# A change to a kernel

A Trainium2 kernel in Tile. Each change is traced through the code before it is run; then its result is given, and at the end why.

## The inputs

From the reference program:

~~~python
D_MODEL = 1024
BATCH = 1
SEQ = 512
DEPTH = 1
CTX_LEN = 256
GRID_W = 64
RET_W = D_MODEL // 2
RET_HEADS = 4
RET_HEAD_DIM = RET_W // RET_HEADS
FOURIER_W = D_MODEL - RET_W
FOURIER_GROUPS = 4
FOURIER_GROUP_DIM = FOURIER_W // FOURIER_GROUPS
MIX_W = RET_W + FOURIER_W
IN_W = 4 * RET_W + FOURIER_W
D_FF = ((8 * D_MODEL // 3 + 127) // 128) * 128
CONV_WIDTH = 3
CHUNK = 128
ROPE_BASE = 10000.0
NORM_EPS = 1e-6
N_MOD = 6
CONV_WIDTH_2 = D_MODEL // 2
CONV_KERNEL = 31
N_HEADS = 8
HEAD_DIM = 64
ATT_WIDTH = N_HEADS * HEAD_DIM
N_BRANCH = 2
D_FF_2 = -(-8 * D_MODEL // (3 * 256)) * 256
IN_COLS = 2 * CONV_WIDTH_2 + 3 * ATT_WIDTH + N_BRANCH * D_MODEL
Q_BLOCK = 128
EPS = 1e-6
_drawn_inputs = setup_inputs
def setup_inputs(seed=0):
    out = dict(first_inputs(seed))
    for name, value in second_inputs(seed + 1).items():
        if name != "x":
            out[name + "_2"] = value
    return out
def setup_inputs(seed=0):
    import zlib
    import numpy as np
    out = dict(_drawn_inputs(seed))
    spreads = {}
    factors = {'conv_b': 5.012,
     'pre_mix_g_2': 5.974,
     'post_mix_g_2': 6.766,
     'pre_ffn_g_2': 16.84,
     'post_ffn_g_2': 29.122,
     'conv_b_2': 8.0,
     'conv_ln_g_2': 29.369,
     'conv_ln_b_2': 28.141}
    for name, (base, spread) in spreads.items():
        noise = np.random.default_rng([zlib.crc32(name.encode()), seed]).standard_normal(out[name].shape)
        drawn = base * np.exp(spread * noise) if base else spread * noise
        out[name] = __import__('jax').numpy.asarray(drawn.astype(out[name].dtype))
    for name, factor in factors.items():
        out[name] = (out[name] * factor).astype(out[name].dtype)
    return out
~~~

## The kernel

This version passes the check below. Parts that the changes do not touch are left out, as marked.

~~~python
import math
import numpy as np
import concourse.bass as bass
import concourse.tile as tile
from concourse import mybir
F32 = mybir.dt.float32
F32R = mybir.dt.float32r
BF16 = mybir.dt.bfloat16
AF = mybir.ActivationFunctionType
ALU = mybir.AluOpType
AX = mybir.AxisListType
P = 128
SEQ, D, CTX = 512, 1024, 256
D_FF = 2816
CK = 31
# ... lines 16 to 22 stand in the diff
PRE = 0
SLOTS = {3: 2, 4: 2, 5: 2, 6: 2, 7: 2, 8: 2}
AH = (1, 0, 2)
FINE = 2
SEGS = (4, 4, 4, 4, 6)
AFTER = (1, 1, 1, 1, 5)
WAIT = (3, 3, 3, 3)
EXTRA = lambda full: {[n for n, e in enumerate(full) if e[3] == k][3] for k in ('out','wo')}
ADA_A, ADA_B = 6, 3
def constants():
    f = np.float32
    c = {}
    c["ident"] = np.eye(P, dtype=f)
    i = np.arange(P)
    lower = (i[:, None] >= i[None, :]).astype(f)
    c["tri"] = np.concatenate([-lower, lower], axis=1)
    m, q = i[:, None], i[None, :]
    c["dpos"] = np.concatenate(
        [np.maximum(q - m, 0), np.maximum(m - q, 0), np.broadcast_to(q + 1, (P, P)), np.broadcast_to(P - q, (P, P))],
        axis=1,
    ).astype(f)
    c["ppos"] = np.stack([127 - i, i, 255 - i, 127 - i, i, 128 + i, 0 * i + 128, 0 * i], axis=1).astype(f)
    t = np.arange(SEQ)
    freqs = (f(10000.0) ** (-np.arange(32, dtype=f) / f(32))).astype(f)
    ang = np.concatenate(
        [(t // 64).astype(f)[:, None] * freqs, (t % 64).astype(f)[:, None] * freqs], axis=1
    ).astype(f)
    cos, sin = np.cos(ang).astype(f), np.sin(ang).astype(f)
    c["rope"] = np.ascontiguousarray(np.concatenate([cos, sin], axis=1))
    tt = t.astype(np.int64)
    kc, ks = np.arange(257), np.arange(1, 256)
    angc = 2 * np.pi * ((tt[:, None] * kc[None]) % SEQ) / SEQ
    angs = 2 * np.pi * ((tt[:, None] * ks[None]) % SEQ) / SEQ
    c["dft_l"] = (np.concatenate([np.cos(angc), np.sin(angs)], axis=1) / np.sqrt(SEQ)).astype(f)
    ae = 2 * np.pi * ((i[:, None] * i[None]) % P) / P
    c["dft_d"] = (np.concatenate([np.cos(ae), np.sin(ae)], axis=1) / np.sqrt(P)).astype(f)
    return c
class Kernel:
    def __init__(self, nc, tc, d, sb, cpool, psp, dram):
# ... lines 62 to 69 stand in the diff
    def ps(self, shape=(P, 512)):
        return self.psp.tile(list(shape), F32, tag="ps", name=self.nm("ps"))
    def t2(self, shape=(P, 512), dt=F32):
        return self.sb.tile(list(shape), dt, tag="t2", bufs=8, name=self.nm("t2"))
    def s8(self, shape, dt=F32):
        return self.sb.tile(list(shape), dt, tag="s8", bufs=10, name=self.nm("s8"))
    def sm(self, shape, dt=F32):
        return self.sb.tile(list(shape), dt, tag="sm", bufs=8, name=self.nm("sm"))
# ... lines 78 to 81 left out
        return self.cp.tile(list(shape), dt, tag=n, name=n, bufs=1)
    def mm3(self, out, lh, ll, rh, rl, start, stop):
        mm = self.nc.tensor.matmul
        mm(out, lh, rh, start=start, stop=False)
        mm(out, ll, rh, start=False, stop=False)
        mm(out, lh, rl, start=False, stop=stop)
# ... lines 88 to 97 stand in the diff
        if wait == 0:
            self._advance(item)
        return item
    def _advance(self, item):
        while item[0] <= 0:
# ... lines 103 to 105 left out
            else:
                w = next(item[1], None)
            if w is None:
                item[0] = None
                self.live.remove(item)
# ... lines 111 to 121 stand in the diff
                self._advance(item)
    def finish(self, *items):
        while any(i[0] is not None for i in items):
            self.tick()
    def flush_background(self):
        for steps in (self.bg, self.bg2):
            while steps:
                steps.pop(0)()
    def dense(self, out, parts):
        n, cost = len(parts), 0
        for i, (lh, ll, rh, rl) in enumerate(parts):
            self.mm3(out, lh, ll, rh, rl, i == 0, i == n - 1)
            cost += out.shape[-1]
            if cost >= 2048:
                cost = 0
                self.tick()
    def set_stream(self, order, ahead=2):
        self.order, self.ready, self.pos, self.done, self.ahead = order, {}, 0, 0, ahead
    def _emit(self, i):
        nc = self.nc
        kind, src, shape, extra = self.order[i]
        raw = self.sb.tile([P, 2048], F32, tag="raw", bufs=2, name=self.nm("raw"))
        rv = raw.rearrange("p (a b) -> p a b", a=shape[0])
        if kind == "w2":
            rv = raw.rearrange("p (a t b) -> p a t b", a=shape[0], t=2)
            for t in range(2):
                nc.sync.dma_start(out=rv[:, :, t, :], in_=src[t])
        else:
            nc.sync.dma_start(out=rv, in_=src)
        if kind == "ada":
            extra(raw)
            return
        if i in self.extra:
            hi, lo = self.s8([P, 2048], F32R), self.s8([P, 2048], F32R)
        else:
            hi = self.sb.tile([P, 2048], F32R, tag="wh", bufs=3, name=self.nm("wh"))
            lo = self.sb.tile([P, 2048], F32R, tag="wl", bufs=3, name=self.nm("wl"))
# ... lines 159 to 165 stand in the diff
            lo.rearrange("p (a b) -> p a b", a=a),
        )
    def chunk(self, key, ahead=None):
        while self.order[self.pos][0] == "ada":
            if self.done <= self.pos:
                self._emit(self.pos)
                self.done = self.pos + 1
            self.pos += 1
        i = self.pos
        assert self.order[i][3] == key, (self.order[i][3], key)
        self.pos += 1
        self.prefetch(self.ahead if ahead is None else ahead)
        return self.ready.pop(i)
    def prefetch(self, want):
        j = i = self.pos - 1
        while j < len(self.order):
# ... lines 182 to 185 left out
            if j >= self.done:
                self._emit(j)
                self.done = j + 1
            j += 1
    def ada_block(self, w, b, sv, col, kind, dst, mul_):
        nc = self.nc
        st = {}
        def step(raw, c):
            r = raw.rearrange("p (j f) -> p j f", j=2)
            if c == 0:
                st["acc"] = self.sb.tile([P, 1024], F32, tag="adaacc", bufs=1, name=self.nm("adaacc"))
                nc.gpsimd.memset(st["acc"], 0.0)
                nc.gpsimd.dma_start(out=st["acc"][0:1, :], in_=b[:, col : col + 1024])
                st["dst"] = dst()
                st["mul"] = mul_() if kind == "G" else None
                if kind == "G":
                    nc.gpsimd.dma_start(out=st["dst"], in_=st["mul"][0].partition_broadcast(P))
            acc = st["acc"]
            for jj in range(2):
                j = 2 * c + jj
                nc.vector.scalar_tensor_tensor(acc, r[:, jj], sv[:, j : j + 1], acc, op0=ALU.mult, op1=ALU.add)
            if c < 3:
                return
# ... lines 209 to 220 stand in the diff
                    nc.tensor.matmul(pg, self.ones, lo, start=False, stop=True)
# ... lines 222 to 238 stand in the diff
            for c in range(4)
        ]
    def square(self, src, ss, i, n):
        nc = self.nc
        junk = self.sb.tile([P, 512], BF16, tag="junk", bufs=1, name=self.nm("junk"))
        nc.scalar.activation(junk[:, : src.shape[-1]], src, AF.Square, accum_out=ss[:, 1 + i : 2 + i])
# ... lines 245 to 249 left out
    def power(self, ss):
        r = self.sm([P, 1])
        self.nc.gpsimd.tensor_tensor(r, ss[:, 0:1], self.mhalf, op=ALU.pow)
        return r
    def rstd(self, srcs, n):
        ss = self.sm([P, 4])
        for i, s in enumerate(srcs):
            self.square(s, ss, i, n)
        return self.power(ss)
    def post_norm(self, yG, ss, xt):
        r = self.power(ss)
        for hf in range(2):
            sl = slice(hf * 512, hf * 512 + 512)
            self.nc.vector.scalar_tensor_tensor(xt[:, sl], yG[hf], r, xt[:, sl], op0=ALU.mult, op1=ALU.add)
    def pre_norm(self, xt, tt, A, B, hh, hl, wait):
# ... lines 265 to 267 left out
        for hf in range(2):
            xn = self.t2()
            nc.vector.tensor_scalar(xn, xt[:, hf * 512 : hf * 512 + 512], r, None, op0=ALU.mult)
            xns.append(xn)
        yield wait
        for hf in range(2):
            xn = xns[hf]
            ps = self.ps()
            for q in range(4):
                nc.tensor.transpose(ps[:, q * P : q * P + P], xn[:, q * P : q * P + P], self.ident)
            h = xn
            for q in range(4):
                k = hf * 4 + q
                sl = slice(q * P, q * P + P)
                if hf == 0:
                    nc.scalar.activation(h[:, sl], ps[:, sl], AF.Identity, scale=A[:, k : k + 1], bias=B[:, k : k + 1])
                else:
                    nc.vector.tensor_scalar(
                        h[:, sl], ps[:, sl], A[:, k : k + 1], B[:, k : k + 1], op0=ALU.mult, op1=ALU.add
                    )
            hv = h.rearrange("p (k t) -> p k t", k=4)
            ks = slice(hf * 4, hf * 4 + 4)
            ts = slice(tt * P, tt * P + P)
            self.split(hv, hh[:, ks, ts], hl[:, ks, ts], eng="act")
    def load_x(self, src):
        self.x = [self.s8([P, 2, D]) for _ in range(2)]
        for i in range(2):
            self.nc.gpsimd.dma_start(
                out=self.x[i], in_=src[i * 256 : i * 256 + 256, :].rearrange("(t p) c -> p t c", p=P))
    def xt(self, tt):
        return self.x[tt // 2][:, tt % 2, :]
    def new_h(self):
        self.hh = self.sb.tile([P, 8, 512], F32R, tag="hh", bufs=1, name=self.nm("hh"))
        self.hl = self.sb.tile([P, 8, 512], F32R, tag="hl", bufs=1, name=self.nm("hl"))
    def columns(self, parts, eng):
        nc = self.nc
        n = sum(r for _, r, _ in parts)
        rows = self.t2([P, P])
        at = 0
        for name, r, src in parts:
            eng.dma_start(out=rows[at : at + r, :], in_=src)
            at += r
        yield 6
        ps = self.ps()
        nc.tensor.transpose(ps[:, :n], rows[:n, :], self.ident[:n, :n])
        t = self.const([P, n], name="cols")
        nc.vector.tensor_copy(t, ps[:, :n])
        at = 0
        for name, r, _ in parts:
            self.cols[name] = t[:, at : at + r]
            at += r
    def rows_of(self, name, lo=None, hi=None):
# ... lines 320 to 322 left out
        if lo is not None:
            ap = ap[:, lo:hi]
        return ap.rearrange("o (r p) -> (o r) p", p=P)
    def build(self):
        nc, d = self.nc, self.d
        self.cols = {}
        self.ident = self.const([P, P], name="ident")
        x0 = [self.s8([P, 2, D]) for _ in range(2)]
        xc = self.s8([P, 2, D])
# ... lines 332 to 336 left out
        self.onesf = self.const([P, P], name="onesf")
        nc.gpsimd.memset(self.onesf, 1.0)
        self.ones = self.const([P, P], F32R, name="ones")
# ... lines 340 to 347 left out
        def ada_load(k2):
            out = []
            for base in (1024, 0):
                if k2 % 2 == 0:
                    raw = self.s8([P, 8, 256])
                else:
                    raw = self.sb.tile([P, 8, 256], F32, tag="raw", bufs=2, name=self.nm("raw"))
# ... lines 355 to 358 left out
        def ada_mm(k2, raws):
            ps = self.ps()
            for n, raw in enumerate(raws):
# ... lines 362 to 366 left out
                hi = self.sb.tile([P, 8, 256], F32R, tag="wh", bufs=3, name=self.nm("wh"))
                lo = self.sb.tile([P, 8, 256], F32R, tag="wl", bufs=3, name=self.nm("wl"))
# ... lines 369 to 408 left out
        def norm_in(xt, tt, ctx):
            r = self.rstd([xt[:, 0:512], xt[:, 512:1024]], D)
            for hf in range(2):
# ... lines 412 to 416 left out
                pv = ps.rearrange("p (k t) -> p k t", k=4)
                ts = slice(tt * P, tt * P + P)
                dst = xnTc[:, hf * 4 : hf * 4 + 4, ts] if ctx else xnT[hf][:, :, ts]
# ... lines 420 to 423 left out
        for tt in range(2):
# ... lines 425 to 427 left out
        for tt in range(2, 4):
            norm_in(x0[tt // 2][:, tt % 2, :], tt, False)
        self.new_h()
        hh, hl = self.hh, self.hl
# ... lines 432 to 434 left out
        def modulate0(k, ctx):
            h = self.t2([P, 256 if ctx else 512])
            src = xnTc[:, k, :] if ctx else xnT[k // 4][:, k % 4, :]
# ... lines 438 to 443 left out
        def ada_tr(k2, pa):
# ... lines 445 to 452 left out
            ks = slice(2 * k2, 2 * k2 + 2)
# ... lines 454 to 456 left out
            nc.vector.scalar_tensor_tensor(A0[:, ks], A0[:, ks], 1.0, gb, op0=ALU.add, op1=ALU.mult)
            bb = cols["bada"][:, ks].unsqueeze(2).to_broadcast([P, 2, 2])
            nc.vector.tensor_tensor(B0[:, ks], m[:, 2:4], bb, op=ALU.add)
        acc = [None] * 6
        wks = [wk, None]
        def keys(ks, which):
            for k in ks:
                if k == 4 and wks[1] is None:
                    wks[1] = self.chunk("k")
                wh, wl = wks[k // 4]
                for a in which:
                    if acc[a] is None:
                        acc[a] = self.ps()
                    ts = slice((a % 4) * P, (a % 4) * P + P)
                    lh, ll = (hh, hl) if a < 4 else (hch, hcl)
                    self.mm3(acc[a], lh[:, k, ts], ll[:, k, ts], wh[:, k % 4, :], wl[:, k % 4, :], k == 0, k == 7)
        LAT, CT = (0, 1, 2, 3), (4, 5)
        for k2 in range(4):
            ks = (2 * k2, 2 * k2 + 1)
            if k2 == 2:
                self.rows = self.s8([P, 2, 1024])
            pa = pas[k2] if k2 < len(pas) else ada_mm(k2, raws[k2])
            if k2 < 3 and len(raws) == k2 + 1:
                raws.append(ada_load(k2 + 1))
# ... lines 481 to 483 left out
            for k in ks:
# ... lines 485 to 491 left out
            for k in ks:
# ... lines 493 to 496 left out
        self.mixer1(hh, hl, hch, hcl, acc)
# ... lines 498 to 500 left out
    def late_columns(self):
        ro, g = self.rows_of, self.nc.gpsimd
        cwv = ro("conv_w")
        for parts in (
# ... lines 505 to 510 left out
        ):
            self.spawn(self.columns(parts, g))
    def make_stream(self):
        d, vec, cols = self.d, self.vec, self.cols
        def b512(w, k0, c0):
            return w.rearrange("(k p) f -> p k f", p=P)[:, k0 : k0 + 4, c0 : c0 + 512]
# ... lines 517 to 524 left out
        w_in2, w_o2 = d["w_in_2"][0], d["w_o_2"][0]
        wfi, wfo = d["w_ffn_in_2"][0], d["w_ffn_out_2"][0]
        order = []
        def add(kind, src, shape, key):
            order.append((kind, src, shape, key))
        for nm_, c0 in (("k", 512), ("v", 1024), ("f", 2048)):
            for c in range(2):
                add("w", b512(w_in, 4 * c, c0), (4, 512), nm_)
        add("w", d["dft_l"].rearrange("(k p) f -> p k f", p=P), (4, 512), "dft")
        for nm_, c0 in (("q", 0), ("g", 1536)):
            for c in range(2):
                add("w", b512(w_in, 4 * c, c0), (4, 512), nm_)
        for hf in range(2):
            for c in (1, 0):
                add("w", b512(w_out, 4 * c, hf * 512), (4, 512), "out")
        self.segs = []
        i = 0
        for n in SEGS:
            self.segs.append(list(range(i, i + n)))
            i += n
        def ffn_order(wu, wd):
            for s, seg in enumerate(self.segs):
                for j, t in enumerate(seg):
                    add("w2", apair(wu, t * P, D_FF + t * P), (8, 256), "up")
                    if s > 0 and j == self.down_after(s):
                        for t2_ in self.segs[s - 1][::2]:
                            add("w", b1024(wd, t2_), (2, 1024), "down")
            for t2_ in self.segs[-1][::2]:
                add("w", b1024(wd, t2_), (2, 1024), "down")
# ... lines 554 to 565 stand in the diff
                add("w", a256(w_in2, 3584 + j * 256), (8, 256), s_)
            elif s_[:2] == "yc":
                add("w", b512(d["w_conv_out_2"][0], 0, j * 512), (4, 512), s_)
            else:
                add("w", b512(d["w_att_out_2"][0], 0, j * 512), (4, 512), s_)
        for hf in range(2):
            for c in range(2):
                add("w", b512(w_o2, 4 * c, hf * 512), (4, 512), "wo")
# ... lines 574 to 582 left out
        ad += one(4096, "A", const(vec["Af"]), col("gf1")) + one(3072, "B", const(vec["Bf"]), None)
        ad += one(5120, "G", Gf, const(d["g_ffn_post"]))
        ad += two(1024, "A", const(vec["A1"]), col("g12")) + two(0, "B", const(vec["B1"]), None)
        ad += two(4096, "A", const(vec["A2"]), col("g22")) + two(3072, "B", const(vec["B2"]), None)
        ad += two(2048, "G", Ga, const(d["post_mix_g_2"]))
        last = two(5120, "G", Gf, const(d["post_ffn_g_2"]))
        ffn2 = [n for n, e in enumerate(order) if e[3] == "up"][22]
        keys_ = [e[3] for e in order]
        out0, up0, u0 = keys_.index("out"), keys_.index("up"), keys_.index("u")
        slots = dict(SLOTS)
        first, end = up0 + ADA_A, u0 - ADA_B
        for i in range(24):
# ... lines 595 to 601 stand in the diff
            full.append(e)
            for _ in range(slots.get(n, 0)):
                full.append(ad.pop(0))
        self.set_stream(full)
        self.extra = EXTRA(full)
        kk = [e[3] if e[0] != "ada" else None for e in full]
        n2 = [n for n, k in enumerate(kk) if k == "wo"][-1]
# ... lines 609 to 615 stand in the diff
    def mixer1(self, hh, hl, hch, hcl, acc):
        nc, d, cols = self.nc, self.d, self.cols
        dec = self.const([P, 8], name="dec")
        nc.gpsimd.dma_start(out=dec[:, 0:4], in_=d["ret_decay_fwd"][0].partition_broadcast(P))
        nc.gpsimd.dma_start(out=dec[:, 4:8], in_=d["ret_decay_bwd"][0].partition_broadcast(P))
        ppos = self.const([P, 8], name="ppos")
        nc.gpsimd.dma_start(out=ppos, in_=d["ppos"])
        tab = self.s8([P, 4, 512])
# ... lines 624 to 629 left out
        dpos = self.t2()
        nc.gpsimd.dma_start(out=dpos, in_=d["dpos"])
        dd = self.t2([P, 256])
        nc.gpsimd.dma_start(out=dd, in_=d["dft_d"])
        lg = self.const([P, 8], name="lg")
        t = self.sm([P, 8])
# ... lines 636 to 643 left out
        for i, (l, p) in enumerate(((lgf, 0), (lgb, 1), (lgf, 2), (lgf, 3), (lgb, 4), (lgb, 5), (lgf, 6), (lgb, 6))):
# ... lines 645 to 655 left out
        self.split(dd, ddh, ddl)
        hv = lambda ap: ap.rearrange("p (h c) -> p h c", h=4)
        def bc(ap, n):
            return ap.unsqueeze(2).to_broadcast([P, 4, n])
        def apply_rope(dst, ps, tt, scale):
            s = self.t2()
            nc.scalar.activation(s, ps, AF.Copy, scale=scale)
            v = s.rearrange("p (h s c) -> p h s c", h=4, s=2)
            cos = cosT[:, tt, :].unsqueeze(1).unsqueeze(1).to_broadcast([P, 4, 2, 64])
            sn = sinT[:, tt, :].unsqueeze(1).unsqueeze(1).to_broadcast([P, 4, 2, 64])
            m2 = self.t2()
            m2v = m2.rearrange("p (h s c) -> p h s c", h=4, s=2)
            nc.gpsimd.tensor_tensor(m2v, v[:, :, ::-1, :], sn, op=ALU.mult)
            nc.vector.tensor_tensor(dst.rearrange("p (h s c) -> p h s c", h=4, s=2), v, cos, op=ALU.mult)
            dv = dst.rearrange("p (h s c) -> p h s c", h=4, s=2)
            nc.vector.tensor_tensor(dv[:, :, 0], dv[:, :, 0], m2v[:, :, 0], op=ALU.subtract)
            nc.vector.tensor_tensor(dv[:, :, 1], dv[:, :, 1], m2v[:, :, 1], op=ALU.add)
        kk = self.s8([P, 4, 512])
        ckv = self.s8([P, 2, 2, 512])
        for a in range(2):
            nc.scalar.copy(ckv[:, a, 0, :], acc[4 + a])
        for a in range(4):
            apply_rope(kk[:, a, :], acc[a], a, 1.0)
        def proj(w, tt, lh=hh, ll=hl):
            ps = self.ps()
            ts = slice(tt * P, tt * P + P)
            self.dense(ps, [
                (lh[:, k, ts], ll[:, k, ts], w[k // 4][0][:, k % 4, :], w[k // 4][1][:, k % 4, :]) for k in range(8)])
            return ps
        vv = self.s8([P, 4, 512])
        w = [self.chunk("v") for _ in range(2)]
        for tt in range(2):
            nc.scalar.copy(ckv[:, tt, 1, :], proj(w, tt, hch, hcl))
        sf = self.const([P, 4, P], name="sf")
        def context():
            for dr in range(2):
                kws = []
                for a in range(2):
                    kw = self.t2()
                    nc.vector.tensor_tensor(hv(kw), hv(ckv[:, a, 0, :]), bc(wts[:, 2 + 2 * dr + a, :], P), op=ALU.mult)
                    kws.append(kw)
                yield 4
                ps = self.ps()
                for h in range(4):
                    hs = slice(h * P, h * P + P)
                    for a in range(2):
                        nc.tensor.matmul(ps[:, hs], kws[a][:, hs], ckv[:, a, 1, hs], start=(a == 0), stop=(a == 1))
                nc.scalar.copy(sf if dr == 0 else stb[:, 3], hv(ps))
        stb = self.s8([P, 4, 4, P])
        ctx = self.spawn(context())
        for tt in range(4):
            nc.scalar.copy(vv[:, tt, :], proj(w, tt))
        def state(dr, n):
            z = self.t2()
            nc.vector.tensor_tensor(hv(z), hv(kk[:, n, :]), bc(wts[:, dr, :], P), op=ALU.mult)
            yield 1
# ... lines 712 to 728 left out
        for tt in range(4):
# ... lines 730 to 759 left out
        def chunk(n):
# ... lines 761 to 771 left out
            st = state(0, n) if n < 3 else None
# ... lines 773 to 810 left out
            ts = slice(n * P, n * P + P)
# ... lines 812 to 814 left out
        for tt in range(4):
# ... lines 816 to 820 left out
        for tt in range(4):
# ... lines 822 to 826 left out
    def out_proj(self, key, mh, ml, order, G, A, B, needs=()):
# ... lines 828 to 831 left out
        w.append(self.chunk(key, ahead=0))
        self.h_ready = [None] * 4
        for group in ((0, 1), (2, 3)):
            for hf in range(2):
                for tt in group:
# ... lines 837 to 839 left out
                    ts = slice(tt * P, tt * P + P)
# ... lines 841 to 859 left out
    def up(self, ps, w, t, hh, hl, cs=slice(0, 512), nk=8):
        wh, wl = w
        fs = slice(t * P, t * P + P)
        self.dense(ps[:, cs], [(wh[:, k, fs], wl[:, k, fs], hh[:, k, cs], hl[:, k, cs]) for k in range(nk)])
# ... lines 864 to 875 left out
    def ffn(self, blk):
        nc, cols = self.nc, self.cols
        hh, hl = self.hh, self.hl
# ... lines 879 to 893 left out
        def act(pa, pb, t, gh, gl):
# ... lines 895 to 901 left out
            self.split(a, gh, gl)
        def down(s, g):
            seg = self.segs[s]
            w = [self.chunk("down") for _ in seg[::2]]
# ... lines 906 to 908 left out
            for tt in range(4):
                ss, yG = self.ssb([P, 4]), []
                for hf in range(2):
                    ps = self.ps()
                    ts, cs = slice(tt * P, tt * P + P), slice(hf * 512, hf * 512 + 512)
                    self.dense(ps, [
                        (g[i][0][:, ts], g[i][1][:, ts], w[i // 2][0][:, i % 2, cs], w[i // 2][1][:, i % 2, cs])
                        for i in range(len(seg))])
                    yy = y[tt // 2][:, tt % 2, cs]
                    if s == 0:
                        nc.scalar.copy(yy, ps)
                    else:
                        nc.vector.tensor_tensor(yy, ps, yy, op=ALU.add)
                    if last:
                        self.square(yy, ss, hf, D)
                        yG.append(self.t2())
                        (nc.vector if tt == 3 else nc.gpsimd).tensor_tensor(yG[hf], yy, G[:, cs], op=ALU.mult)
                if last:
# ... lines 927 to 929 left out
                    if blk == 1:
                        nc.scalar.dma_start(out=self.xs[tt * P : tt * P + P, :], in_=xt)
                        self.h_ready.append(self.spawn(
                            self.pre_norm(xt, tt, self.vec["A1"], self.vec["B1"], self.hh, self.hl, WAIT[tt]), urgent=URGENT))
# ... lines 934 to 936 left out
        for s, seg in enumerate(self.segs):
            gh, gl = self.s8([P, 4, 512], F32R), self.s8([P, 4, 512], F32R)
            g = [(gh[:, i, :], gl[:, i, :]) for i in range(4)]
            if len(seg) > 4:
                gm = self.s8([P, 4, 512], F32R)
                g += [(gm[:, i, :], gm[:, 2 + i, :]) for i in range(2)]
            if s == 0:
                self.up_first("up", lambda i, pa, pb: act(pa, pb, seg[i], *g[i]))
            for j in range(2 if s == 0 else 0, len(seg)):
                w = self.chunk("up")
                pa, pb = self.ps(), self.ps()
                self.up(pa, w, 0, hh, hl)
                self.up(pb, w, 1, hh, hl)
# ... lines 950 to 957 left out
    def mixer2(self):
        nc, d, cols = self.nc, self.d, self.cols
        hh, hl = self.hh, self.hl
        u = self.s8([P, 4, 512])
        ca = self.s8([P, 4, 512])
        half = self.sb.tile([P, 1024], F32, tag="adaacc", bufs=1, name=self.nm("taps"))
        def conv_steps(j):
            cw = lambda k: cols["cw2"][:, k * 4 + j : k * 4 + j + 1]
            def first():
                if j == 3:
                    nc.scalar.activation(
                        ca[:, j, :], u[:, j, :], AF.Identity, scale=cw(CK - 1), bias=cols["cb2"][:, j : j + 1])
                    return
                nc.vector.tensor_scalar(
                    ca[:, j, :], u[:, j, :], cw(CK - 1), cols["cb2"][:, j : j + 1], op0=ALU.mult, op1=ALU.add)
            def tap(sh):
                w = cw(CK - 1 - sh)
                if j == 3:
                    m = half[:, sh % 2 * 512 : sh % 2 * 512 + SEQ - sh]
                    nc.scalar.activation(m, u[:, j, : SEQ - sh], AF.Identity, scale=w)
                    nc.gpsimd.tensor_tensor(ca[:, j, sh:], ca[:, j, sh:], m, op=ALU.add)
                    return
                nc.vector.scalar_tensor_tensor(
                    ca[:, j, sh:], u[:, j, : SEQ - sh], w, ca[:, j, sh:], op0=ALU.mult, op1=ALU.add)
            return [first] + [(lambda sh=sh: tap(sh)) for sh in range(1, CK)]
        last = {}
        def ev_u(j, pv, pg):
            s = self.t2()
            last["sig"] = nc.scalar.activation(s, pg, AF.Sigmoid)
            nc.vector.tensor_tensor(u[:, j, :], pv, s, op=ALU.mult)
            if j < 3:
                self.bg += conv_steps(j)
            else:
                self.bg2 = conv_steps(j)
        self.rate = RATE
        self.up_first("u", ev_u)
        for j in range(2, 4):
            w = self.chunk("u")
            pv, pg = self.ps(), self.ps()
# ... lines 997 to 1010 stand in the diff
        nc.vector.tensor_copy(tri, nt)
        ntri, msk = tri[:, 0], tri[:, 1]
        nbig = self.const([P, P], F32R, name="nbig")
        nc.vector.tensor_scalar(nbig, self.ident, -1e30, None, op0=ALU.mult)
        nones = self.const([P, P], F32R, name="nones")
        nc.vector.tensor_scalar(nones, self.onesf, -1.0, None, op0=ALU.mult)
# ... lines 1017 to 1022 stand in the diff
                ps = self.ps()
                self.up(ps, w, t, hh, hl)
                nc.scalar.activation(dst[:, j, :], ps, AF.Copy, scale=sc)
        def gcs(j):
            if j % 2 == 0:
                gc[j // 2] = self.s8([P, 4, 512])
            w = self.chunk(f"gc{j}")
            for t in range(2):
                ps = self.ps()
                self.up(ps, w, t, hh, hl)
                n = 2 * j + t
                nc.vector.tensor_copy(gc[n // 4][:, n % 4, :], ps)
# ... lines 1035 to 1037 left out
        def head(h):
            j, b = h // 2, slice(64 * (h % 2), 64 * (h % 2) + 64)
            zs = [self.ps(), self.ps(), self.ps()]
            for i in (1, 3, 2, 0):
                u_, c0, c1 = AT[i]
                mm(zs[u_][:, c0:c1], kT[b, j, i * P : i * P + P], qT[b, j, i * P : 512], start=i < 3)
                mm(zs[u_][:, c0 : c0 + P], nbig, msk, start=False)
            L = [None] * 3
            for u_ in (1, 2, 0):
                n = WD[u_]
                t = self.t2()
                act(t[:, :n], zs[u_][:, :n], AF.Abs)
                act(t[:, :n], t[:, :n], AF.Exp, scale=-1.0)
                act(t[:, :n], t[:, :n], AF.Ln, bias=1.0)
                nc.vector.scalar_tensor_tensor(t[:, :n], zs[u_][:, :n], 0.0, t[:, :n], op0=ALU.max, op1=ALU.add)
                lh, ll = self.t2(dt=F32R), self.t2(dt=F32R)
                self.split(t[:, :n], lh[:, :n], ll[:, :n], eng="dve")
                L[u_] = (lh, ll)
            yield 3
            for i in (3, 2, 1, 0):
                u_, c0, c1 = AT[i]
                for i2 in range(3, i - 1, -1):
                    u2, d0, d1 = AT[i2]
                    for pc in L[u2]:
                        mm(zs[u_][:, c1 - (d1 - d0) : c1], ntri if i2 == i else nones, pc[:, d0:d1], start=False)
            a = [None] * 3
            for u_ in (2, 1, 0):
                n = WD[u_]
                t = self.t2()
                act(t[:, :n], zs[u_][:, :n], AF.Exp)
                ah, al = self.t2(dt=F32R), self.t2(dt=F32R)
                self.split(t[:, :n], ah[:, :n], al[:, :n])
                a[u_] = (ah, al)
            yield 2
            ps = self.ps()
            vs = slice(j * P, j * P + P)
            for i in range(4):
                u_, c0, c1 = AT[i]
                self.mm3(ps[:, i * P : 512], vh[:, i, vs], vl[:, i, vs], a[u_][0][:, c0:c1], a[u_][1][:, c0:c1],
                         i == 0, i == 3)
            self.split(ps[b, :], oTh[b, j, :], oTl[b, j, :])
        with self.tc.issue_after(last["sig"].ins):
            table = nc.scalar.preload_act_table_set("natural_log_exp_and_others")
# ... lines 1081 to 1107 stand in the diff
                nc.tensor.matmul(pm, self.onesf, ca[:, j, :], start=(j == 0), stop=(j == 3))
            for j in range(4):
                nc.vector.scalar_tensor_tensor(ca[:, j, :], pm, -1.0 / 512, ca[:, j, :], op0=ALU.mult, op1=ALU.add)
            sqs = []
            for j in range(4):
                sq = self.t2()
                nc.scalar.activation(sq, ca[:, j, :], AF.Square)
                sqs.append(sq)
            yield 1
            pv = self.ps()
            for j in range(4):
                nc.tensor.matmul(pv, self.onesf, sqs[j], start=(j == 0), stop=(j == 3))
            t = self.t2()
            tv = t.rearrange("p (k c) -> p k c", k=4)
            nc.vector.tensor_tensor(
                tv, pv.rearrange("p (k c) -> p k c", k=4), self.ident.unsqueeze(1).to_broadcast([P, 4, P]), op=ALU.mult)
            v = self.sm([P, 8])
            nc.vector.tensor_reduce(v[:, 0:4], tv, axis=AX.X, op=ALU.add)
            nc.vector.tensor_scalar(v[:, 0:4], v[:, 0:4], 1.0 / 512, EPS, op0=ALU.mult, op1=ALU.add)
            nc.gpsimd.tensor_tensor(v[:, 4:8], v[:, 0:4], self.mhalf.to_broadcast([P, 4]), op=ALU.pow)
            yield 1
            pr = self.ps()
            for k in range(4):
                nc.tensor.matmul(
                    pr[:, k * P : k * P + P], v[:, 4 + k : 5 + k].to_broadcast([P, P]), self.ident, start=True, stop=True)
# ... lines 1133 to 1144 stand in the diff
            with self.tc.issue_after(last["exp"].ins):
                last["silu"] = nc.scalar.activation(
# ... lines 1147 to 1156 stand in the diff
            for t in range(2):
                ps = self.ps()
                self.up(ps, w, t, hh, hl)
                s = self.t2()
                with self.tc.issue_after(last["silu"].ins):
                    nc.scalar.activation(s, ps, AF.Sigmoid)
# ... lines 1163 to 1168 stand in the diff
                self.up(ps, w, q, oTh, oTl, nk=4)
                s = sg[t]
# ... lines 1171 to 1177 stand in the diff
                ps = self.ps()
# ... lines 1179 to 1186 stand in the diff
        self.load_x(self.xs)
        merge(1, w, 3, gates(3))
        self.out_proj("wo", mh, ml, (0, 1), self.rows[:, 0, :], self.vec["A2"], self.vec["B2"])
def tile_kernel(nc, tc, d):
    with (
        tc.tile_pool(name="cst", bufs=1) as cst,
        tc.tile_pool(name="sb", bufs=1) as sb,
# ... lines 1194 to 1204 left out
def kernel(**inputs):
# ... lines 1206 to 1210 left out
    for name, a in named:
        arrays[f"in_{name}"] = a
        d[name] = nc.dram_tensor(f"in_{name}", a.shape, mybir.dt.from_np(a.dtype), kind="ExternalInput").ap()
    d["out"] = nc.dram_tensor("out_0", _OUT[0], mybir.dt.from_np(np.dtype(_OUT[1])), kind="ExternalOutput").ap()
# ... lines 1215 to 1218 left out
~~~

## The check

Each version is built for the chip and then run in the instruction-level simulator with its race detector on. The run must end, and the outputs must be finite and agree with the reference within bounds. A version can fail by a data race, a semaphore race, a deadlock, NaN or inf, wrong values, a read of memory that it has not written, or a refusal by the build. The simulator fills memory that was never written with NaN and refuses most reads of bytes that still belong to an earlier tile. Tile gives a tile its slot at its first write; tiles of one tag take their slots in the order in which the code first writes them, while other ready work may be reordered; a deadlock over slots is found when the kernel is built. The race detector takes semaphore waits and drains, with what follows from them, as order. Queue order serves between TensorE's matmuls and transposes, except in the row-tile case below; on another engine it does not order a compute instruction's write after an earlier compute instruction's read, whatever the distance. It also counts as data races, when nothing orders them, two engines on one PSUM bank and 32-partition quadrant, reads included; two matmuls from different row tiles of one tiling mode into one bank and quadrant; and two Pool instructions in which different Q7 cores both read or both write the same 16 partitions, the cores being counted from each operand's start partition. A wait on an engine's compute instruction covers its earlier compute instructions. Most reads of SBUF or PSUM bytes last written under another tensor's name are refused, padding included.

## Change 1, to the kernel above

~~~diff
--- before.py
+++ after.py
@@ -16,7 +16,12 @@
 EPS = 1e-6
 RS = 128.0 ** -0.5
 URGENT = 400
-RATE = 3
+RATE = 1
+RA, RB = (8,0,2), (5,1,5)
+LNW = 0
+HU, LU = 0, 0
+ATT = 'qk0 v2 qk1 gc0 qk2 gc1 qk3 gc2 gc3 ga0 ga1'
+HEADS = {'qk0': 0, 'v2': 1, 'qk1': 2, 'gc0': 3, 'qk2': 4, 'gc1': 5, 'qk3': 6, 'gc2': 7}
 SMALL = 'sync'
 SMALL2 = 'gpsimd'
 DORD = 'v x0 x1 X1 a0 k c'.split()
@@ -62,8 +67,8 @@
         self.nc, self.tc, self.d = nc, tc, d
         self.sb, self.cp, self.psp, self.dram = sb, cpool, psp, dram
         self.n = 0
-        self.bg, self.bg2, self.rate = [], [], 0
-        self.live = []
+        self.bg, self.bg2, self.rate, self.credit = [], [], 0, 0
+        self.live, self.blocks = [], 0
     def nm(self, s):
         self.n += 1
         return f"{s}_{self.n}"
@@ -88,10 +93,10 @@
     def split(self, src, hi, lo, eng="act"):
         nc = self.nc
         if eng == "act":
-            nc.scalar.copy(hi, src)
+            a = nc.scalar.copy(hi, src)
         else:
-            nc.vector.tensor_copy(hi, src)
-        nc.vector.tensor_tensor(lo, src, hi.bitcast(F32), op=ALU.subtract)
+            a = nc.vector.tensor_copy(hi, src)
+        return a, nc.vector.tensor_tensor(lo, src, hi.bitcast(F32), op=ALU.subtract)
     def spawn(self, gen, wait=0, urgent=0):
         item = [wait, gen, urgent]
         self.live.append(item)
@@ -111,11 +116,13 @@
                 return
             item[0] += w
     def tick(self):
-        for _ in range(self.rate):
-            if self.bg:
-                self.bg.pop(0)()
-        if self.bg2:
-            self.bg2.pop(0)()
+        self.credit += self.rate
+        n, self.credit = int(self.credit), self.credit % 1
+        for steps, n, at in ((self.bg, n, 1), (self.bg2, self.rate and 1, 0)):
+            for step in steps[:n]:
+                with self.tc.issue_after(self.anchor[at].ins):
+                    step()
+            del steps[:n]
         for item in list(self.live):
             if item[0] is not None:
                 item[0] -= 1
@@ -159,7 +166,7 @@
         pieces = FINE if i in self.fine else 1
         for n in range(pieces):
             sl = slice(n * 2048 // pieces, (n + 1) * 2048 // pieces)
-            self.split(raw[:, sl], hi[:, sl], lo[:, sl])
+            self.anchor = self.split(raw[:, sl], hi[:, sl], lo[:, sl])
         a = shape[0]
         self.ready[i] = (
             hi.rearrange("p (a b) -> p a b", a=a),
@@ -209,12 +216,20 @@
             self.spawn(reduce(acc))
         def reduce(acc):
             dst = st["dst"]
-            yield 8
-            mul = mul_() if kind == "A" else None
+            parts = []
+            self.blocks += 1
+            early = self.blocks <= 3
+            R0, R1, R2 = RA if early else RB
+            yield R0
             for hf in range(2):
-                hi, lo = self.t2(dt=F32R), self.t2(dt=F32R)
-                self.split(acc[:, hf * 512 : hf * 512 + 512], hi, lo)
-                yield 2
+                if hf == 0 or not R1:
+                    for h2 in range(2) if R1 else (hf,):
+                        hi, lo = self.t2(dt=F32R), self.t2(dt=F32R)
+                        self.split(acc[:, h2 * 512 : h2 * 512 + 512], hi, lo)
+                        parts.append((hi, lo))
+                    yield R2
+                mul = mul_() if kind == "A" else None
+                hi, lo = parts[hf]
                 if kind == "G":
                     pg = self.ps()
                     nc.tensor.matmul(pg, self.ones, hi, start=True, stop=False)
@@ -222,17 +237,32 @@
                     sl = slice(hf * 512, hf * 512 + 512)
                     nc.vector.tensor_tensor(dst[:, sl], pg, dst[:, sl], op=ALU.mult)
                     continue
-                ps = self.ps()
-                for q in range(4):
-                    o = ps[:, 2 * q : 2 * q + 2]
-                    nc.tensor.matmul(o, hi[:, q * P : q * P + P], self.ones[:, 0:2], start=True, stop=False)
-                    nc.tensor.matmul(o, lo[:, q * P : q * P + P], self.ones[:, 0:2], start=False, stop=True)
+                if early:
+                    ps = self.ps()
+                    for q in range(4):
+                        o = ps[:, 2 * q : 2 * q + 2]
+                        nc.tensor.matmul(o, hi[:, q * P : q * P + P], self.ones[:, 0:2], start=True, stop=False)
+                        nc.tensor.matmul(o, lo[:, q * P : q * P + P], self.ones[:, 0:2], start=False, stop=True)
+                    ks = slice(hf * 4, hf * 4 + 4)
+                    if kind == "A":
+                        nc.vector.scalar_tensor_tensor(
+                            dst[:, ks], ps[:, 0:8:2], 1.0, mul[:, ks], op0=ALU.add, op1=ALU.mult)
+                    else:
+                        nc.vector.tensor_copy(dst[:, ks], ps[:, 0:8:2])
+                    continue
+                ps, t, m = self.ps(), self.t2(), self.sm([P, 4])
+                nc.tensor.matmul(ps, self.ones, hi, start=True, stop=False)
+                nc.tensor.matmul(ps, self.ones, lo, start=False, stop=True)
+                tv = t.rearrange("p (k c) -> p k c", k=4)
+                nc.vector.tensor_tensor(
+                    tv, ps.rearrange("p (k c) -> p k c", k=4), self.ident.unsqueeze(1).to_broadcast([P, 4, P]),
+                    op=ALU.mult)
                 ks = slice(hf * 4, hf * 4 + 4)
                 if kind == "A":
-                    nc.vector.scalar_tensor_tensor(
-                        dst[:, ks], ps[:, 0:8:2], 1.0, mul[:, ks], op0=ALU.add, op1=ALU.mult)
+                    nc.vector.tensor_reduce(m, tv, axis=AX.X, op=ALU.add)
+                    nc.vector.scalar_tensor_tensor(dst[:, ks], m, 1.0, mul[:, ks], op0=ALU.add, op1=ALU.mult)
                 else:
-                    nc.vector.tensor_copy(dst[:, ks], ps[:, 0:8:2])
+                    nc.vector.tensor_reduce(dst[:, ks], tv, axis=AX.X, op=ALU.add)
         wv = w.rearrange("(p j) c -> p j c", j=8)
         return [
             ("ada", wv[:, 2 * c : 2 * c + 2, col : col + 1024], (2, 1024), (lambda raw, c=c: step(raw, c)))
@@ -554,12 +584,13 @@
         ffn_order(w_up, w_down)
         for j in range(4):
             add("w2", apair(w_in2, j * P, 512 + j * P), (8, 256), "u")
-        for c in range(2):
-            add("w", b512(w_in2, 4 * c, 2048), (4, 512), "v2")
         for s_ in self.ORDER2:
-            j = int(s_[2])
+            j = int(s_[-1])
             if s_[:2] == "qk":
                 add("w2", apair(w_in2, 1024 + j * P, 1536 + j * P), (8, 256), s_)
+            elif s_ == "v2":
+                for c in range(2):
+                    add("w", b512(w_in2, 4 * c, 2048), (4, 512), s_)
             elif s_[:2] == "gc":
                 add("w", a256(w_in2, 2560 + j * 256), (8, 256), s_)
             elif s_[:2] == "ga":
@@ -595,7 +626,7 @@
             n = first + i * (end - first) // 24
             slots[n] = slots.get(n, 0) + 1
         for i in range(4):
-            slots[ffn2 + i] = 1
+            slots[ffn2 + 10 + i] = 1
         ad += last
         full = []
         for n, e in enumerate(order):
@@ -609,7 +640,7 @@
         self.fine = set()
         for st in (kk.index("up"), kk.index("u"), n2 + 1):
             self.fine |= set(range(st, st + 3))
-    ORDER2 = ["qk0", "gc0", "qk1", "gc1", "qk2", "gc2", "qk3", "gc3", "ga0", "yc0", "yc1", "ya0", "ga1", "ga2", "ya1", "ga3"]
+    ORDER2 = (ATT + " yc0 yc1 ya0 ga2 ya1 ga3").split()
     @staticmethod
     def down_after(s):
         return AFTER[s]
@@ -997,14 +1028,6 @@
             self.up(pv, w, 0, hh, hl)
             self.up(pg, w, 1, hh, hl)
             ev_u(j, pv, pg)
-        vh, vl = self.s8([P, 4, 512], F32R), self.s8([P, 4, 512], F32R)
-        w = [self.chunk("v2") for _ in range(2)]
-        for tt in range(4):
-            ps = self.ps()
-            ts = slice(tt * P, tt * P + P)
-            self.dense(ps, [
-                (hh[:, k, ts], hl[:, k, ts], w[k // 4][0][:, k % 4, :], w[k // 4][1][:, k % 4, :]) for k in range(8)])
-            self.split(ps, vh[:, tt, :], vl[:, tt, :])
         nt = self.t2([P, 2, P])
         nc.gpsimd.dma_start(out=nt, in_=d["tri"].rearrange("p (a c) -> p a c", a=2))
         tri = self.const([P, 2, P], F32R, name="tri")
@@ -1017,6 +1040,15 @@
         qT, kT = self.s8([P, 4, 512]), self.s8([P, 4, 512])
         oTh, oTl = self.s8([P, 4, 512], F32R), self.s8([P, 4, 512], F32R)
         gc = [None, None]
+        vh, vl = self.s8([P, 4, 512], F32R), self.s8([P, 4, 512], F32R)
+        def values():
+            w = [self.chunk("v2") for _ in range(2)]
+            for tt in range(4):
+                ps = self.ps()
+                ts = slice(tt * P, tt * P + P)
+                self.dense(ps, [
+                    (hh[:, k, ts], hl[:, k, ts], w[k // 4][0][:, k % 4, :], w[k // 4][1][:, k % 4, :]) for k in range(8)])
+                self.split(ps, vh[:, tt, :], vl[:, tt, :])
         def qk(j):
             w = self.chunk(f"qk{j}")
             for t, dst, sc in ((0, qT, 0.125), (1, kT, 1.0)):
@@ -1081,27 +1113,17 @@
         def act(*a, **k):
             with self.tc.issue_after(table.ins):
                 last["exp"] = nc.scalar.activation(*a, **k)
-        qk(0)
-        hd = [self.spawn(head(0))]
-        gcs(0)
-        hd.append(self.spawn(head(1)))
-        qk(1)
-        self.finish(*hd[:1])
-        hd.append(self.spawn(head(2)))
-        gcs(1)
-        self.finish(*hd[:2])
-        hd.append(self.spawn(head(3)))
-        qk(2)
-        self.finish(*hd[:3])
-        hd.append(self.spawn(head(4)))
-        gcs(2)
-        self.finish(*hd[:4])
-        hd.append(self.spawn(head(5)))
-        qk(3)
-        self.finish(*hd[:5])
-        hd.append(self.spawn(head(6)))
-        gcs(3)
-        self.flush_background()
+        gs = []
+        def gas(j):
+            if j == 0:
+                self.flush_background()
+                ln.append(self.spawn(norm(), wait=LNW, urgent=LU))
+                gs.append(self.s8([P, 4, 512]))
+            w = self.chunk(f"ga{j}")
+            for t in range(2):
+                ps = self.ps()
+                self.up(ps, w, t, hh, hl)
+                nc.scalar.copy(gs[0][:, 2 * j + t, :], ps)
         def norm():
             pm = self.ps()
             for j in range(4):
@@ -1133,12 +1155,18 @@
             for j in range(4):
                 nc.vector.tensor_tensor(ca[:, j, :], ca[:, j, :], pr, op=ALU.mult)
             yield 0
-        ln = self.spawn(norm())
-        self.finish(*hd)
-        hd.append(self.spawn(head(7)))
-        self.finish(ln)
+        ln, hd = [], []
+        for st in ATT.split():
+            if st == "v2":
+                values()
+            else:
+                {"qk": qk, "gc": gcs, "ga": gas}[st[:2]](int(st[2]))
+            h = HEADS.get(st)
+            if h is not None:
+                self.finish(*hd[: max(h - 1, 0)])
+                hd.append(self.spawn(head(h), urgent=HU))
+        self.finish(*hd, *ln)
         self.rate = 0
-        self.finish(*hd)
         uh, ul = self.s8([P, 4, 512], F32R), self.s8([P, 4, 512], F32R)
         for j in range(4):
             s = self.t2()
@@ -1147,10 +1175,9 @@
                     s, ca[:, j, :], AF.Silu, scale=cols["lng"][:, j : j + 1], bias=cols["lnb"][:, j : j + 1])
             self.split(s, uh[:, j, :], ul[:, j, :])
         with self.tc.issue_after(last["silu"].ins):
-            for g in gc:
+            for g in gc + gs:
                 nc.scalar.activation(g, g, AF.Sigmoid)
-        mh = [self.s8([P, 4, 512], F32R) for _ in range(2)]
-        ml = [self.s8([P, 4, 512], F32R) for _ in range(2)]
+        mh, ml = [None] * 2, [None] * 2
         def gates(j):
             w = self.chunk(f"ga{j}")
             out = []
@@ -1163,6 +1190,8 @@
                 out.append(s)
             return out
         def merge(c, w, j, sg):
+            if j % 2 == 0:
+                mh[c], ml[c] = self.s8([P, 4, 512], F32R), self.s8([P, 4, 512], F32R)
             for t in range(2):
                 q = 2 * (j % 2) + t
                 ps = self.ps()
@@ -1171,7 +1200,6 @@
                 nc.vector.tensor_tensor(s, ps, s, op=ALU.mult)
                 nc.vector.tensor_tensor(s, s, gc[c][:, q, :], op=ALU.add)
                 self.split(s, mh[c][:, q, :], ml[c][:, q, :])
-        sg = gates(0)
         for c in range(2):
             w = self.chunk(f"yc{c}")
             for q in range(4):
@@ -1179,8 +1207,8 @@
                 self.up(ps, w, q, uh, ul, nk=4)
                 nc.vector.tensor_tensor(gc[c][:, q, :], ps, gc[c][:, q, :], op=ALU.mult)
         w = self.chunk("ya0")
-        merge(0, w, 0, sg)
-        merge(0, w, 1, gates(1))
+        for j in range(2):
+            merge(0, w, j, [gs[0][:, 2 * j + t, :] for t in range(2)])
         sg = gates(2)
         w = self.chunk("ya1")
         merge(1, w, 2, sg)
~~~

### Trace

1. The diff, hunk by hunk.
- Constants: `RATE` 3 to 1; `RA`, `RB`, `LNW`, `HU`, `LU`, `ATT` and `HEADS` are new.
- `__init__`: adds `credit` and `blocks`.
- `split`: returns its two instructions.
- `tick`: background steps go through `issue_after(self.anchor[at].ins)`, one per list per tick.
- `_emit`: stores `self.anchor`.
- `reduce`: new delays; of the A and B blocks, those among the first three blocks keep the narrow matmul, later ones use a full bank, an identity mask and a reduce (tags `t2`, `sm`, `ps`).
- `make_stream`: the `v2` chunks move inside `ORDER2`; the last ada slots move by 10.
- `mixer2`: the `v2` projection becomes `values()`, run after `qk(0)`; heads are spawned per `HEADS`; ga0 and ga1 go into a new s8 tile `gs`; `mh` and `ml` are created in `merge`.

2. `tick` and `anchor`. With rate 1, credit reaches 1, n is 1 and credit returns to 0. For `bg2`, `self.rate and 1` gives 1. Is `anchor` set before the first tap? Taps exist only after `ev_u`, and `_emit` has by then split many chunks. With rate 0, both slices are empty. The names are defined.

3. `reduce`. Early blocks use RA=(8,0,2): split, yield 2, matmul, for each half. Later blocks use RB=(5,1,5): at hf 0 both halves are split into `parts`, one yield 5 follows, and at hf 1 `hf == 0 or not R1` is false, so `parts[1]` is read. `parts[hf]` exists in both forms. In the late form the ones-matmul puts the column sum on all partitions, and the mask keeps the column equal to the partition, so the reduce over 128 columns gives the value for [p,k]. Each DVE operation has at most one PSUM input, and the bank takes one start over 512 columns. Sound.

4. Stream order. `ORDER2` is qk0, v2, qk1, gc0, qk2, gc1, qk3, gc2, gc3, ga0, ga1, yc0, yc1, ya0, ga2, ya1, ga3. `int(s_[-1])` of "v2" is 2 and is unused there. Consumption runs qk(0), then `values()` taking two v2 chunks, and so on; after the ATT loop come yc0, yc1, ya0, gates(2), ya1, and at the end gates(3). The keys match the assert in `chunk`.

5. Are the values written before a head reads them? The old code projected all four `vh` blocks before `qk(0)` and the first head. The new code runs `qk(0)`, then `h = HEADS["qk0"]` = 0 and `self.spawn(head(0), urgent=0)`, and only then `values()`. With wait 0, `spawn` calls `_advance`; head 0 emits its first part and meets `yield 3`, so item[0] = 0 + 3 = 3.

6. The ticks inside `values()` by hand. `dense` has 8 parts, each adding 512, so it ticks at i=3 and at i=7. `chunk` does not tick.
- tt=0: i=3 gives item 2; i=7 gives item 1; then `self.split(ps, vh[:, 0, :], vl[:, 0, :])`.
- tt=1: i=3 gives item 0. `_advance` runs the second part (the `nones`/`ntri` matmuls, Exp, splits) and `yield 2` leaves item 2. i=7 gives item 1; then block 1 is split.
- tt=2: i=3 gives item 0. `_advance` runs the third part, in the middle of the dense of block 2.
- tt=3 has not begun.

7. What the third part reads: `for i in range(4): ... self.mm3(ps[:, i * P : 512], vh[:, i, vs], vl[:, i, vs], ...)`. At that point only `vh[:, 0]`, `vh[:, 1]` and the same blocks of `vl` have a writer in the code. Blocks 2 and 3 are read by i=2 and i=3; their splits come after the end of the tt=2 dense and of the tt=3 dense. Could something delay the head? The urgent branch of `_advance` is partly left out, but `item[2]` is 0, the countdown is printed, and `tick` ends in `self._advance(item)`. `self.finish(*hd[:0])` holds nothing back.

8. Could dependency tracking save it? A read that comes first in program order takes no dependency on a later write; the later split of block 2 becomes a write that follows that read. So the matmul takes bytes of the slot that the current `vh` has not written. `vh` got its slot at the block 0 split. The tag `s8` has ten slots, which earlier s8 tiles of mixer1 and the ffn (`kk`, `vv`, the `gh`/`gl` pairs) have rotated through, so blocks 2 and 3 most likely hold an older tile's data, or else unwritten memory. The simulator refuses the read in either case.

9. Does the build reach a slot deadlock first? s8 holders when gc1 is first written, in gcs(2): rows, u, ca, qT, kT, vh, vl, gc0, oTh and oTl, which is ten. gc1 therefore waits for u, qT or kT. Known ticks: 8 in u from j=2 on, 4 in qk0, 8 in v2, 4 each in qk1, gc0, qk2, gc1 and qk3, and 2 in gc2, in all 42. So about 51 of 93 taps are emitted after that write. Those taps need no new slot. Their anchors are splits of chunks up to ga1, whose wh slot needs only the gc2 matmuls, and those need two PSUM banks rather than gc1 itself. The flushed taps carry no anchor. No cycle closes as long as ready taps may overtake the waiting copy, which they may.

10. `gs` is the next s8 tile. Head 7 is spawned at gc2, and its first part, the last reader of qT and kT, is emitted at once. Those slots free for `gs` before ga0 needs them. `mh[0]`/`ml[0]` come after all heads finished, so vh, vl and the other freed tiles serve. The space closes on the printed lines.

11. Remaining places. `norm` starts at ga0 after `flush_background`, so all taps on `ca` precede its matmuls. Head 1 is spawned after `values()`, and later heads find all of `vh`; gc2's head 7 has qk3 behind it. `merge(0, ...)` works in place on `gs` after its Sigmoid. These hold.

12. Weighing. The early read by head 0 is fixed by the emission order and so occurs on every schedule. The slot pressure at gc1 is only a possible stall and would be met in the build. Stale bytes might otherwise show as wrong values, but the refusal of the read comes before any comparison. The forecast is a read of `vh`/`vl` blocks 2 and 3 before they are written.

Verdict before the run: it reads memory that it has not written, or goes out of bounds (chance of passing: 4 in 100).

### Result

The version read memory that it had not written, or went out of bounds.

~~~text
RuntimeError: Attempt to read data for sbuf tensor s8_868_5486 (id: 630) accessed memory that's potentially conflicting with
  - s8_673_4125 (line 80, 
~~~

## Trying a fix

Steps 5 to 7 found this fault. The refused read of `s8_868_5486`, most likely `vh` or `vl`, over bytes kept by `s8_673_4125` fits their blocks 2 and 3; the message is cut. Head 0 needs a gate on the last split.

~~~diff
--- before.py
+++ after.py
@@ -1050,4 +1050,5 @@
                     (hh[:, k, ts], hl[:, k, ts], w[k // 4][0][:, k % 4, :], w[k // 4][1][:, k % 4, :]) for k in range(8)])
                 self.split(ps, vh[:, tt, :], vl[:, tt, :])
+            last["values"] = True
         def qk(j):
             w = self.chunk(f"qk{j}")
@@ -1102,4 +1103,6 @@
                 a[u_] = (ah, al)
             yield 2
+            while "values" not in last:
+                yield 1
             ps = self.ps()
             vs = slice(j * P, j * P + P)
~~~

Head 0 now polls at ticks 5 to 8 and emits its last part at the first tick of `qk(1)`, after all four splits. It holds six `t2` tiles of eight while head 1 emits its first part, as later heads already overlap with their successors. Order of `s8` first writes stays vh, vl, oTh, oTl, gc0. The remaining risk is the wait of gc1 for a slot, or a fault that the refusal hid. Chance of passing: 77 in 100.

The patched version passed the check.

The patched version passed in the simulator and was not run on a chip. The gate cures the fault: the value matmuls of head 0 now follow the last split in the emitted order. What it gives up is the place of that part inside `values()`, moved from its fifth tick to the first of `qk(1)`. No printed line shows another place to mend: head 1 is spawned after `values()`. The build found no slot deadlock at gc1.

## Why change 1 failed

The deciding rule is the check's: most reads of bytes that still belong to an earlier tile are refused, and this matmul's read is one of them. Dependencies follow program order, so a split emitted after the matmul cannot be waited for. Before the change these lines were protected by the `v2` projection, which wrote all four blocks ahead of `qk(0)` and the first head.

A chip would be harmed: by the code, the value matmuls of head 0 would read stale bytes in blocks 2 and 3 of `vh` and `vl` (not run).

The trace in hindsight. The forecast was right, and steps 5 to 7 decided it. Step 8 left open whether blocks 2 and 3 held an older tile's data or unwritten memory, and the message shows an older `s8` tile. Step 9's 42 known ticks recount as 8+4+8+20+2, leaving at most 51 of 93 taps. Its freedom from a slot cycle rested partly on assumed scheduling; the failing version ran into the simulator, so its build found no deadlock, and the patched version passed. Step 7 allowed for left-out lines in `_advance`, and both results fit its reading.

To carry over. When a producer is moved behind the spawn of a generator that consumes it, count the ticks inside the producer against the generator's yields, and check that every block read has been written before that part is emitted.
